# A change to a kernel

A Trainium2 kernel in raw Bass. Each change is traced through the code before it is run; then its result is given, and at the end why.

## The inputs

From the reference program:

~~~python
D_MODEL = 1024
BATCH = 1
SEQ = 128
DEPTH = 4
DEC_BATCH = 1
DEC_SEQ = 256
PAST_LEN = 128
GRID_W = 64
N_MIXERS = 3
N_ATTN_LAYERS = (DEPTH + 2) // 3
N_POOL_LAYERS = (DEPTH + 1) // 3
N_RET_LAYERS = DEPTH // 3
HEAD_DIM = 128
N_HEADS = D_MODEL // HEAD_DIM
N_KV_HEADS = 2
Q_BLOCK = 128
ROPE_THETA = 10000.0
POOL_WINDOWS = (2, 4, 8, 16)
POOL_GROUP = D_MODEL // 4
RET_HEADS = 8
RET_DK = D_MODEL // RET_HEADS
RET_DV = 2 * RET_DK
RET_CHUNK = 128
N_GROUPS = 4
EXPERTS_PER_GROUP = 4
N_EXPERTS = N_GROUPS * EXPERTS_PER_GROUP
D_EXPERT = 256
TOP_K_IN_GROUP = 2
EPS = 1e-6
kernel_name = 'hybrid_diffusion_trunk_step'
~~~

The reference program's inputs, by name, type and shape:

~~~text
x_prompt: float32 [1, 128, 1024]
x_sample: float32 [1, 256, 1024]
cache_k: float32 [1, 2, 128, 2, 128]
cache_v: float32 [1, 2, 128, 2, 128]
state_ret: float32 [1, 1, 2, 8, 128, 256]
c: float32 [1, 1024]
c_ctx: float32 [1024]
norm1: float32 [4, 1024]
norm2: float32 [4, 1024]
w_ada: float32 [4, 1024, 6144]
b_ada: float32 [4, 6144]
attn_w_qkv: float32 [2, 1024, 1536]
attn_q_norm: float32 [2, 128]
attn_k_norm: float32 [2, 128]
attn_w_o: float32 [2, 1024, 1024]
pool_w: float32 [1, 4, 256, 256]
pool_scale: float32 [1, 1024]
ret_w_in: float32 [1, 1024, 6144]
ret_decay_logit: float32 [1, 2, 8]
ret_norm: float32 [1, 2048]
ret_w_out: float32 [1, 2048, 1024]
moe_w_router_g: float32 [4, 1024, 4]
moe_b_router_g: float32 [4, 4]
moe_w_router_e: float32 [4, 1024, 16]
moe_b_router_e: float32 [4, 16]
moe_w_gate: float32 [4, 16, 1024, 256]
moe_w_up: float32 [4, 16, 1024, 256]
moe_w_down: float32 [4, 16, 256, 1024]
norm_f: float32 [1024]
~~~

## The kernel

This version passes the check below. Parts that the changes do not touch are left out, as marked.

~~~python
from contextlib import ExitStack
import numpy as np
D = 1024
KD = D // 128
SEQ, DEC, PAST = 128, 256, 128
TILES = (SEQ + DEC) // 128
T = TILES * 128
COND = (0, 1, 1)
DEPTH = 4
HEADS, KV, HD = 8, 2, 128
NQKV = (HEADS + 2 * KV) * HD
NQK = HEADS + KV
RH, RK, RV = 8, 128, 256
GROUPS, PER = 4, 4
EXPERTS = GROUPS * PER
FE = 256
CAP = 64
SLOTS = 2 * CAP
# ... lines 19 to 24 left out
EPS = 1e-6
# ... lines 26 to 31 left out
def shape_constants():
    p = np.arange(128, dtype=np.float32)
    ident = np.eye(128, dtype=np.float32)
# ... lines 35 to 50 left out
    scale = np.float32(RK ** -0.5)
# ... lines 52 to 59 left out
    rope = np.stack([np.stack([cos, cos], 2), np.stack([-sin, sin], 2)], 1).reshape(2, 128, 2 * 128)
    rope = np.ascontiguousarray(rope.transpose(1, 0, 2))
# ... lines 62 to 67 left out
def build_trunk(nc, A, O, depth=DEPTH):
    import concourse.bass as bass
    from concourse import mybir
    F, R, I32 = mybir.dt.float32, mybir.dt.float32r, mybir.dt.int32
    ALU, ACT, AX = mybir.AluOpType, mybir.ActivationFunctionType, mybir.AxisListType
    ds = bass.ds
    PE, V, S, G = nc.tensor, nc.vector, nc.scalar, nc.gpsimd
    size = lambda shape: 4 * int(np.prod(shape))
# ... lines 76 to 81 left out
    def keep(name, shape, dt=F):
        return place(name, shape, dt)[0]
# ... lines 84 to 88 left out
    dn_ring = [keep(f"down_weights{i}", [2, D]) for i in range(4)]
    dn2_at = dn_at + 2 * size([2, D])
    gate_bc = keep("gate_bc", [2, D])
    tmp_at = top[0]
    tmp = keep("residual_term", [2, 512])
    mraw = keep("ada_raw", [DEPTH, 48, 2])
    mods = keep("mods", [48, 2])
    kb = keep("const_base", [3 * 128 + 2 + 4 + QUADS - 1 + 64 + STEPS + EXPERTS * EXPERTS + UNITS + 2 * EXPERTS])
    vecs = keep("vector_rows", [3, 128])
    vT = keep("vectors", [96 + 192])
    cond32 = keep("cond_columns", [KD, 32])
    wr = keep("router_weights", [DEPTH, KD, 32])
    rb = keep("router_bias", [DEPTH, 20])
# ... lines 102 to 107 stand in the diff
    unit_ids = keep("unit_experts", [DEPTH, UNITS], I32)
# ... lines 109 to 115 stand in the diff
    def region(*items, start=base):
        out, at = [], start
        for name, shape, *dt in items:
            t, at = place(name, shape, *(dt or [F]), at=at)
# ... lines 120 to 129 stand in the diff
    (oT, qT), _ = region(("oT", [HEADS, T]), ("qT", [HEADS, T]))
    (hp, win_a, win_b, icnt), _ = region(("h_padded", [KD, PW]), ("win_a", [2, PW]), ("win_b", [2, PW]),
                                         ("inv_count", [4, PW]), start=mix0)
    (uT,), dn_end = region(("pool_u", [KD, PW]), start=dn2_at)
    assert dn_end <= dn2_at + 2 * size([2, D])
    (yTo, rMT), dn_end = region(("yT_odd", [RH, T]), ("ret_mask", [RH, 128]), start=dn2_at)
# ... lines 136 to 147 stand in the diff
    assert dn_end <= dn_at + 2 * size([2, D])
    (yTe,), _ = region(("yT_even", [RH, T]))
    (hlo,), _ = region(("h_lo", [TILES, D], R))
# ... lines 151 to 158 stand in the diff
                                   start=mod_at)
    assert hg_end <= mod_at + size([4, D])
    (ofin,), _ = region(("y_final", [TILES, D]), start=mix0)
    y_rows = nc.dram_tensor("y_by_slot", (EXPERTS * CAP + UNITS * SUB, D), F, kind="Internal").ap()
    ident, tri, iota = kb[:, 0:128], kb[:, 128:256], kb[:, 256:384]
# ... lines 164 to 173 left out
    ps = [nc.alloc_psum_tensor(f"bank{i}", [128, 512], F) for i in range(8)]
    sems = {}
    def sem(name):
        if name not in sems:
            sems[name] = nc.alloc_semaphore(name)
        return sems[name]
# ... lines 180 to 223 left out
        CREDIT.update(ret_in_sb=1, ret_gate_sb=1, ret_yT_sb=1, ret_O_ps=1, state_stored=16)
# ... lines 225 to 228 left out
    def atleast(eng, name, n):
        eng.wait_ge(sem(name), n + CREDIT.get(name, 0))
# ... lines 231 to 282 left out
        for half in range(2):
# ... lines 284 to 291 left out
    def _(sp):
# ... lines 293 to 326 left out
        for l in range(depth):
# ... lines 328 to 338 left out
            if l % 3 == 2:
# ... lines 340 to 353 left out
                sp.wait_ge(sem("ret_y"), RH)
# ... lines 355 to 415 left out
            sp.dma_start(dst, ofin[:, t, :]).then_inc(sem("stored"), 16)
        sp.wait_ge(sem("stored"), 16 * TILES)
# ... lines 418 to 429 stand in the diff
            last = PE.matmul(ps[bank][:, q * 128:(q + 1) * 128],
# ... lines 431 to 445 stand in the diff
        for kk in range(2):
            for g in range(4):
# ... lines 448 to 482 left out
    def pe_attention(pe, l):
        f, a = first_panel["mix", l], l // 3
        def turn(heads, banks):
            for h in heads:
                b = ps[banks[h % len(banks)]]
                done = NQK * a + h
                if h - heads[0] >= len(banks):
                    pe.wait_ge(sem("qkT_sb"), done + 1 - len(banks))
                for t in range(TILES):
                    last = PE.transpose(b[:, t * 128:(t + 1) * 128], qkv[:, t, h * HD:(h + 1) * HD], ident)
                if h >= HEADS:
                    last = PE.transpose(b[:, 384:512], ckv[:, 0, (h - HEADS) * HD:(h - HEADS + 1) * HD], ident)
                last.then_inc(sem("qkT_ps"), 1)
# ... lines 496 to 499 left out
        pe.wait_ge(sem("hT_dve"), KD // 2 * (2 * l + 1))
        pe.wait_ge(sem("hT_act"), KD // 2 * (2 * l + 1))
        for i in range(3):
            panel_landed(pe, f + i)
            if i == 1 and l:
                pe.wait_ge(sem("gate_bc"), 4 * (2 * l + 1))
            if i == 2:
                pe.wait_ge(sem("qkv_sb"), 9 * a + 3)
            for t in range(TILES):
                pe_project(pe, f + i, t, KD, lambda k, t: hT[:, k, t * 128:(t + 1) * 128], (0, 4, 0)[i] + t)
                if l or i or t:
                    ada_turn(FIRST_ADA + 3 * i + t)
# ... lines 512 to 521 stand in the diff
        turn(range(0, HEADS), (4, 5, 6))
        if l == 0:
# ... lines 524 to 532 stand in the diff
        pe.wait_ge(sem("qk_ready"), 3 * TILES * (a + 1))
        turn(range(HEADS, NQK), (0, 1))
        pe.wait_ge(sem("qkT_sb"), NQK * (a + 1))
        def scores(h):
# ... lines 537 to 539 left out
            PE.matmul(ps[b0][:, 0:128], qT[:, h, 0:128], kT[:, g, 0:128], start=True, stop=True)
            PE.matmul(ps[b0][:, 128:512], qT[:, h, 128:256], kT[:, g, 128:512], start=True, stop=True)
            PE.matmul(ps[b0 + 1][:, 0:384], qT[:, h, 256:384], kT[:, g, 128:512], start=True, stop=True)\
# ... lines 543 to 588 left out
        if l == 0:
            pe_static_columns(pe, STATIC_ADA - 1)
# ... lines 591 to 598 stand in the diff
            for t in range(TILES):
# ... lines 600 to 606 left out
    def pe_retention(pe, l):
        f = first_panel["mix", l]
# ... lines 609 to 616 stand in the diff
                pe.wait_ge(sem(f"ada_landed{2 + j}"), 48 * (STATIC_ADA // 2) + 48 * h)
# ... lines 618 to 646 left out
        def mix(h):
# ... lines 648 to 671 left out
            pe.wait_ge(sem("ret_state_out"), h + 1)
            PE.matmul(ps[5][:, 0:256], rST[:, 2, :], rv[:, 2, :], start=True, stop=False)
            PE.matmul(ps[5][:, 0:256], rqf[:, 1, :], rs1[:, 0, :], start=False, stop=False)
            PE.matmul(ps[5][:, 0:256], rqb[:, 1, :], rs0[:, 1, :], start=False, stop=True).then_inc(sem("ret_O_ps"), 1)
# ... lines 676 to 697 left out
        for half in range(2):
# ... lines 699 to 709 left out
    def pe_route(pe, l):
        n = 2 * l + 1
        pe.wait_ge(sem("hT_dve"), KD // 2 * (n + 1))
        pe.wait_ge(sem("hT_act"), KD // 2 * (n + 1))
        pe.wait_ge(sem("router_pad"), 1)
        pe.wait_ge(sem("router_landed"), 64 * DEPTH)
        for kk in range(2):
            for g in range(4):
# ... lines 718 to 728 stand in the diff
            PE.matmul(ps[2][:, t * 16:(t + 1) * 16], tri, asg[:, t, :], start=True, stop=t == 0)
            for u in range(t):
                PE.matmul(ps[2][:, t * 16:(t + 1) * 16], ones[:], asg[:, u, :], start=False, stop=u == t - 1)
# ... lines 732 to 738 stand in the diff
                last = PE.matmul(ps[half][:], Pm[:, j, t, :], part[:, t, half * 512:half * 512 + 512],
                                 start=t == 0 and n == 0, stop=t == TILES - 1 and n == 1)
        last.then_inc(sem(signal), 1)
    def pe_gathered_T(pe, signal):
        for k in range(KD):
            last = PE.transpose(ps[k // 4][:, (k % 4) * 128:(k % 4) * 128 + 128],
                                hgt[:].rearrange("p (c k) -> p k c", k=KD)[:, k, :], ident)
# ... lines 746 to 801 left out
        for half in range(2):
# ... lines 803 to 821 left out
        for half in range(2):
# ... lines 823 to 833 left out
    def _(pe):
        pe.wait_ge(sem("vec_landed"), 32)
        pe.wait_ge(sem("const_landed"), 16)
        for a in range(3):
            last = PE.transpose(ps[0][:, a * 96:(a + 1) * 96], vecs[0:96, a, :], ident[0:96, 0:96])
# ... lines 839 to 844 left out
        for l in range(depth):
# ... lines 846 to 859 stand in the diff
                pe_row(pe, l, q)
# ... lines 861 to 864 left out
        pe.wait_ge(sem("rstd"), TILES * (2 * depth + 1))
        for half in range(2):
            for q in range(4):
                last = PE.matmul(ps[4 + half][:, q * 128:(q + 1) * 128],
                                 vT[:, 72 + 4 * half + q:73 + 4 * half + q].broadcast_to([128, 128]), ident,
# ... lines 870 to 878 left out
    def _(dve):
        step = Order(dve, "dve_step")
# ... lines 881 to 898 left out
        def ada_mod(l, idx, p, bank=4):
            atleast(dve, "ada_col", idx + 1)
# ... lines 901 to 916 stand in the diff
                    last = V.tensor_scalar(hT_out(l, sub, k, c), src, mod_col(1 + 3 * sub, k, c),
                                           mod_col(3 * sub, k, c), ALU.mult, ALU.add)
                last.then_inc(sem("hT_dve"), 1)
        def residual(l, order):
            b = prj_base[l] + (3 * TILES if l % 3 == 0 else 0)
            dve.wait_ge(sem("gate_bc"), 4 * (2 * l + 1))
            for m in range(2 * TILES):
# ... lines 924 to 929 left out
                V.tensor_tensor(tmp[:, m % 2, :], ps[3 * half + t][:], gate_bc[:, COND[t], half * 512:half * 512 + 512],
                                ALU.mult).then_inc(sem("mix_term"), 1)
        def attention(l):
# ... lines 933 to 937 left out
            for i, (h0, h1) in enumerate(((0, 4), (4, 8), (8, NQK))):
# ... lines 939 to 949 left out
                for t in range(TILES):
# ... lines 951 to 966 left out
                    V.tensor_tensor(qkv[:, t, o], qkv[:, t, o], ropet[:, o], ALU.add).then_inc(sem("qk_ready"), 1)
# ... lines 968 to 971 left out
            def maxima(h):
# ... lines 973 to 978 left out
                V.tensor_scalar(mx[:, 2 + h % 2, :], mx[:, h % 2, :], -float(HD) ** -0.5, None, ALU.mult).then_inc(sem("neg_max"), 1)
# ... lines 980 to 995 left out
        def pool(l):
            dve.wait_ge(sem("pool_pads"), 1)
            dve.wait_ge(sem("hT_dve"), KD // 2 * (2 * l + 1))
            dve.wait_ge(sem("hT_act"), KD // 2 * (2 * l + 1))
            dve.wait_ge(sem("count_landed"), 16)
            for g, win in enumerate(WINDOWS):
# ... lines 1002 to 1012 left out
                V.tensor_tensor(uT[:, 2 * g:2 * g + 2, PAD:PW - PAD], dst[:, :, PAD:PW - PAD],
                                hp[:, 2 * g:2 * g + 2, PAD:PW - PAD], ALU.subtract).then_inc(sem("pool_u"), 1)
                dve.wait_ge(sem("pool_u"), g + 1)
        def decay_tables():
# ... lines 1017 to 1033 left out
            for h in range(RH):
# ... lines 1035 to 1037 left out
                V.tensor_tensor(rMT[:, h, :], rMT[:, h, :], rof[:, h % 2, 0:128], ALU.add).then_inc(sem("mask_done"), 1)
        def retention(l):
            decay_tables()
            dve.wait_ge(sem("mask_exp"), 2 * RH + 1)
            dve.wait_ge(sem("mask_done"), RH)
            with dve.Fori(0, RH) as h:
                step.enter(h, 5)
                dve.wait_ge(sem("ret_qkv"), h + 1)
                V.tensor_copy(rqkv[:, 1, :], ps[1][:]).then_inc(sem("ret_in_sb"), 1)
# ... lines 1047 to 1052 left out
                V.tensor_copy(rqT[:], ps[5][:, 0:T]).then_inc(sem("ret_T_sb"), 1)
# ... lines 1054 to 1082 left out
                V.tensor_tensor(rof[:], rof[:], rg[:], ALU.mult).then_inc(sem("ret_y"), 1)
# ... lines 1084 to 1094 left out
        def route(l):
# ... lines 1096 to 1123 left out
            for t in range(TILES):
                last = V.tensor_tensor(asg[:, t, :].rearrange("p (g e) -> p g e", g=4),
# ... lines 1126 to 1135 stand in the diff
        counted, excl = rt[:, 480:544], rt[:, 544:560]
        def units(l):
# ... lines 1138 to 1148 left out
            step(V.tensor_tensor(excl, incl, nov, ALU.subtract))
# ... lines 1150 to 1158 left out
            step(V.tensor_tensor(uprod, b(excl), numbers, ALU.is_gt))
            step(V.tensor_tensor(ue[:], ue[:], uprod, ALU.subtract))
# ... lines 1161 to 1166 stand in the diff
            step(V.tensor_reduce(rank_u[:, t, :], uprod, AX.X, ALU.add))
            step(V.tensor_tensor(rank_u[:, t, :], rank_u[:, t, :], first, ALU.subtract))
# ... lines 1169 to 1178 left out
        def token_slots(l):
# ... lines 1180 to 1195 left out
            step(last)
            for i, oh in enumerate((oh1, oh2)):
# ... lines 1198 to 1213 stand in the diff
                last = V.tensor_tensor(Pm[:, j, t, :].rearrange("p (s c) -> p s c", s=units_n),
                                       iota[:, 0:width].unsqueeze(1).broadcast_to([128, units_n, width]),
# ... lines 1216 to 1237 left out
        def row(l, q):
# ... lines 1239 to 1244 left out
            V.tensor_tensor(act[:], ps[2][:, FE:2 * FE], silu[:], ALU.mult).then_inc(sem("row_act"), 1)
# ... lines 1246 to 1248 left out
        def more(n, p):
# ... lines 1250 to 1252 left out
            V.tensor_tensor(act[:], ps[2][:, FE:2 * FE], silu[:], ALU.mult).then_inc(sem("o_act"), 1)
        def combine(l):
            for t in range(TILES):
# ... lines 1256 to 1258 left out
                term = V.tensor_tensor(ytok[:, 1, t, :], ytok[:, 1, t, :], gate_bc[:, COND[t], :], ALU.mult)
# ... lines 1260 to 1264 left out
        dve.wait_ge(sem("vT_ps"), 1)
        V.memset(cond32[:], 0.0)
# ... lines 1267 to 1273 stand in the diff
                collect(0, 0, FIRST_ADA)
                finish_mods(0, (0, 1))
# ... lines 1276 to 1281 left out
            elif l % 3 == 1:
                pool(l)
            else:
                retention(l)
            residual(l, step)
# ... lines 1287 to 1296 stand in the diff
            units(l)
            shares(l)
            for q in range(ROWS):
# ... lines 1300 to 1302 left out
                elif q <= TILES:
                    unit_ranks(q - 1)
            more_quads(dve, more, passes, l)
            dve.wait_ge(sem("gate_bc"), 4 * (2 * l + 2))
# ... lines 1307 to 1313 stand in the diff
            for half in range(2):
                o = slice(half * 512, half * 512 + 512)
                last = V.scalar_tensor_tensor(ofin[:, t, o], x[:, t, o], rstd[:, t:t + 1], ps[4 + half][:], ALU.mult, ALU.mult)
            last.then_inc(sem("final_ready"), 1)
    @block.scalar
    def _(act_e):
        e = act_e
        step = Order(e, "act_step")
        def sum_squares(n):
            if n == 0:
                e.wait_ge(sem("x_landed"), 32)
            if n:
                e.wait_ge(sem("msq"), TILES * n)
            for t in range(TILES):
                if n % 2:
# ... lines 1329 to 1348 stand in the diff
                for c, src in enumerate((ps[k % 4][:, 0:128], ps[k % 4][:, 128:T])):
# ... lines 1350 to 1366 stand in the diff
            S.activation(mpan[:], ps[bank][:, 0:ADA_N], ACT.Copy).then_inc(sem("ada_evac"), 1)
        def attention(l):
            a = l // 3
            e.dma_start(ckv[:, 0, :], A["cache_k"][0, a].rearrange("s h d -> s (h d)")).then_inc(sem("cache_landed"), 16)
            e.dma_start(ckv[:, 1, :], A["cache_v"][0, a].rearrange("s h d -> s (h d)")).then_inc(sem("cache_landed"), 16)
            e.dma_start(gqk[:, 0, :], A["attn_q_norm"][a:a + 1, :].broadcast_to([128, HD])).then_inc(sem("attn_landed"), 16)
            e.dma_start(gqk[:, 1, :], A["attn_k_norm"][a:a + 1, :].broadcast_to([128, HD])).then_inc(sem("attn_landed"), 16)
            e.dma_start(rope[:], A["k_rope"]).then_inc(sem("attn_landed"), 32)
            def panel_rows(i):
                for t in range(TILES):
                    e.wait_ge(sem("proj_done"), prj_base[l] + 3 * i + t + 1)
                    S.activation(qkv[:, t, i * 512:(i + 1) * 512], ps[(0, 4, 0)[i] + t][:], ACT.Copy).then_inc(sem("qkv_sb"), 1)
                    if l == 0:
# ... lines 1380 to 1388 stand in the diff
                    e.dma_start(y_rows[SLOTS * (ROWS + p):SLOTS * (ROWS + p + 1), :], tmp[:].rearrange("p a n -> p (a n)"))\
                        .then_inc(sem("zeros_stored"), 16)
# ... lines 1391 to 1398 stand in the diff
                if h < HEADS:
                    S.activation(qT[:, h, :], b[:, 0:T], ACT.Copy).then_inc(sem("qkT_sb"), 1)
                else:
                    S.activation(kT[:, h - HEADS, 0:128], b[:, 0:128], ACT.Copy)
                    S.activation(kT[:, h - HEADS, 128:256], b[:, 384:512], ACT.Copy)
                    S.activation(kT[:, h - HEADS, 256:512], b[:, 128:384], ACT.Copy).then_inc(sem("qkT_sb"), 1)
            e.dma_start(O["new_cache_k"][0, a].rearrange("s h d -> s (h d)"), qkv[:, 0, HEADS * HD:NQK * HD])\
                .then_inc(sem("cache_stored"), 16)
            e.dma_start(O["new_cache_v"][0, a].rearrange("s h d -> s (h d)"), qkv[:, 0, NQK * HD:])\
                .then_inc(sem("cache_stored"), 16)
            def soft(h):
# ... lines 1410 to 1414 left out
                for u, (src, lo, hi) in enumerate(units):
                    S.activation(prob[:, h % 2, lo:hi], src, ACT.Exp, bias=stat[:, 6 + 3 * (h % 2) + u:7 + 3 * (h % 2) + u],
                                 scale=float(HD) ** -0.5, accum_out=stat[:, 12 + 3 * (h % 2) + u:13 + 3 * (h % 2) + u])\
                        .then_inc(sem("prob"), 1)
            def probs_T(h):
# ... lines 1420 to 1423 left out
                S.activation(probT[:, h % 2, 0:512], ps[4][:], ACT.Copy).then_inc(sem("probT_sb"), 1)
                e.wait_ge(sem("probT_ps"), 2 * n + 2)
                S.activation(probT[:, h % 2, 512:896], ps[5][:, 0:384], ACT.Copy).then_inc(sem("probT_sb"), 1)
# ... lines 1427 to 1429 left out
            for h in range(HEADS):
# ... lines 1431 to 1439 left out
                S.activation(oT[:, h, :], ps[6][:, 0:T], ACT.Copy).then_inc(sem("oT_sb"), 1)
                if l == 0:
                    ada_copy(20 + 3 * h, 7)
            if l == 0:
                for idx in range(42, STATIC_ADA):
# ... lines 1445 to 1451 stand in the diff
            e.wait_ge(sem("decay_in"), 1)
            S.activation(rsm[:, 32:48], rsm[:, 16:32], ACT.Exp).then_inc(sem("decay_exp"), 1)
            e.wait_ge(sem("log_decay"), 1)
            lgc = lambda d, h: rsm[:, 96 + 8 * d + h:97 + 8 * d + h]
            for h in range(RH):
                if h >= 2:
                    e.wait_ge(sem("mask_done"), h - 1)
                S.activation(rMT[:, h, :], kret[:, 0:128], ACT.Exp, scale=lgc(0, h)).then_inc(sem("mask_exp"), 1)
                S.activation(rof[:, h % 2, 0:128], kret[:, 256:384], ACT.Exp, scale=lgc(1, h)).then_inc(sem("mask_exp"), 1)
                S.activation(rdf[:, h, :], kret[:, 512:640], ACT.Exp, scale=lgc(0, h))
                S.activation(rdb[:, h, :], kret[:, 640:768], ACT.Exp, scale=lgc(1, h))
            S.activation(rsm[:, 112:120], rsm[:, 96:104], ACT.Exp, scale=kret[:, 768:769])
            S.activation(rsm[:, 120:128], rsm[:, 104:112], ACT.Exp, scale=kret[:, 769:770])
            S.activation(rsm[:, 128:144], rsm[:, 96:112], ACT.Exp, scale=128.0).then_inc(sem("mask_exp"), 1)
            st_in, st_out = A["state_ret"], O["new_state_ret"]
            e.wait_ge(sem("mask_done"), RH)
            with e.Fori(0, RH) as h:
                atleast(e, "ret_O_ps", h)
                e.dma_start(rs0[:], st_in[0, 0, :, ds(h, 1)].rearrange("a o k v -> k (a o) v")).then_inc(sem("state_in"), 16)
                e.wait_ge(sem("ret_qkv"), h + 1)
                for t in (0, 2):
                    S.activation(rqkv[:, t, :], ps[t][:], ACT.Copy).then_inc(sem("ret_in_sb"), 1)
                e.wait_ge(sem("ret_gate"), h + 1)
                S.activation(rg[:, 0:2, :], ps[3][:].rearrange("p (t v) -> p t v", t=2), ACT.Silu)
                S.activation(rg[:, 2, :], ps[4][:, 0:256], ACT.Silu).then_inc(sem("ret_gate_sb"), 1)
                e.wait_ge(sem("ret_T_ps"), h + 1)
                S.activation(rkT[:], ps[6][:, 0:T], ACT.Copy).then_inc(sem("ret_T_sb"), 1)
                e.wait_ge(sem("ret_U_ps"), h + 1)
                atleast(e, "state_stored", 16 * h)
                S.activation(rso[:], ps[5][:].rearrange("p (a v) -> p a v", a=2), ACT.Copy).then_inc(sem("ret_state_out"), 1)
                e.wait_ge(sem("ret_state_out"), h + 1)
                e.dma_start(st_out[0, 0, :, ds(h, 1)].rearrange("a o k v -> k (a o) v"), rso[:]).then_inc(sem("state_stored"), 16)
# ... lines 1484 to 1486 left out
                for c in range(2):
                    e.wait_ge(sem("ret_yT_ps"), 2 * h + c + 1)
                    S.activation((yTe, yTo)[c][:, ds(h, 1), :].rearrange("p o t -> p (o t)"), ps[6 - c][:, 0:T], ACT.Copy)\
                        .then_inc(sem("ret_yT_sb"), 1)
        def route(l):
# ... lines 1492 to 1501 stand in the diff
            n = ROWS * l + q
            e.wait_ge(sem("row_gather"), 2 * n + 1)
            if n:
                e.wait_ge(sem("row_hT"), n)
            S.activation(hgt[:, 0:512], ps[0][:], ACT.Copy).then_inc(sem("row_hgt_act"), 1)
        def row_turned(l, q):
# ... lines 1508 to 1511 left out
            S.activation(hg[:, q % 2, 0:4, :], ps[0][:].rearrange("p (k s) -> p k s", k=4), ACT.Copy).then_inc(sem("row_hg_act"), 1)
        def row(l, q):
# ... lines 1514 to 1517 left out
            S.activation(silu[:], ps[2][:, 0:FE], ACT.Silu).then_inc(sem("row_silu"), 1)
# ... lines 1519 to 1523 left out
            S.activation(actT[:], ps[3][:, 0:256].rearrange("p (c s) -> p c s", c=2), ACT.Copy).then_inc(sem("row_actT_sb"), 1)
            if rows_of(l, q):
                e.wait_ge(sem(f"y_stored{par}"), 16 * rows_of(l, q))
            for half in range(2):
                e.wait_ge(sem("row_down"), 2 * n + half + 1)
                S.activation(ybuf[:, par, half * 512:half * 512 + 512], ps[6 + half][:], ACT.Copy).then_inc(sem("row_y"), 1)
# ... lines 1530 to 1532 left out
            e.dma_start(y_rows[SLOTS * q:SLOTS * q + SLOTS, :], ybuf[:, par, :]).then_inc(sem(f"y_stored{par}"), 16)
        def more(n, p):
            atleast(e, "o_gather", 2 * n + 2)
            S.activation(hgt[:, 0:512], ps[0][:], ACT.Copy)
            S.activation(hgt[:, 512:1024], ps[1][:], ACT.Copy).then_inc(sem("o_hgt"), 1)
            atleast(e, "o_hT", n + 1)
            S.activation(hg[:, 1, 0:4, :], ps[0][:].rearrange("p (k s) -> p k s", k=4), ACT.Copy)
            S.activation(hg[:, 1, 4:8, :], ps[1][:].rearrange("p (k s) -> p k s", k=4), ACT.Copy).then_inc(sem("o_hg"), 1)
            atleast(e, "o_gateup", n + 1)
            S.activation(silu[:], ps[2][:, 0:FE], ACT.Silu).then_inc(sem("o_silu"), 1)
            atleast(e, "o_actT", n + 1)
            S.activation(actT[:], ps[3][:, 0:256].rearrange("p (c s) -> p c s", c=2), ACT.Copy).then_inc(sem("o_actT_sb"), 1)
            atleast(e, "o_down", n + 1)
            S.activation(ybuf[:, 1, 0:512], ps[6][:], ACT.Copy)
            S.activation(ybuf[:, 1, 512:1024], ps[7][:], ACT.Copy).then_inc(sem("o_y"), 1)
            atleast(e, "o_y", n + 1)
            e.dma_start(y_rows[ds(SLOTS * ROWS + SLOTS * p, SLOTS), :], ybuf[:, 1, :]).then_inc(sem("o_stored"), 16)
            atleast(e, "o_stored", 16 * n + 16)
        def scale_rows(l):
            for t in range(TILES):
                e.wait_ge(sem(f"y_gathered{t}"), 32 * (l + 1))
                S.activation(ytok[:, 0, t, :], ytok[:, 0, t, :], ACT.Copy, scale=rt[:, 403 + t:404 + t]).then_inc(sem("y_scaled"), 1)
# ... lines 1555 to 1568 left out
        for l in range(depth):
            norm(l, 0)
            if l:
                gate(2 * l)
            if l % 3 == 0:
# ... lines 1574 to 1582 stand in the diff
            row_gathered(l, 0)
            row_turned(l, 0)
# ... lines 1585 to 1593 left out
    def _(pool):
        for name, c in CREDIT.items():
            pool.sem_inc(sem(name), c)
        def inverse_root(n):
            for t in range(TILES):
                pool.wait_ge(sem("msq"), TILES * n + t + 1)
                G.tensor_tensor(rstd[:, t:t + 1], msq[:, t:t + 1], hpow[:, 0:1], ALU.pow).then_inc(sem("rstd"), 1)
        def combine(l):
# ... lines 1602 to 1609 left out
            for t in range(TILES - 1):
                pool.wait_ge(sem("moe_term"), (TILES - 1) * l + t + 1)
                G.tensor_tensor(x[:, t, :], x[:, t, :], ytok[:, 1, t, :], ALU.add).then_inc(sem(f"moe_added{t}"), 1)
        G.memset(wr[:, :, :, 20:32], 0.0).then_inc(sem("router_pad"), 1)
        G.memset(tmp[:], 0.0).then_inc(sem("zeros"), 1)
        pool.wait_ge(sem("const_landed"), 16)
        for l in range(depth):
# ... lines 1617 to 1623 left out
            elif l % 3 == 1:
                for lo, hi in ((0, POFF[0]), (POFF[0] + SEQ, POFF[1]), (POFF[1] + DEC, PW)):
                    last = G.memset(hp[:, :, lo:hi], 0.0)
                last.then_inc(sem("pool_pads"), 1)
            else:
                with pool.Fori(0, RH) as h:
                    pool.wait_ge(sem("ret_var"), h + 1)
                    G.tensor_tensor(rsm[:, 176:179], rsm[:, 172:175], hpow[:, 0:3], ALU.pow).then_inc(sem("ret_rstd"), 1)
            for m in range(2 * TILES):
                half, t = m // TILES, m % TILES
                o = slice(half * 512, half * 512 + 512)
# ... lines 1635 to 1643 stand in the diff
_INS = ["x_prompt", "x_sample", "cache_k", "cache_v", "state_ret", "w_ada", "b_ada", "attn_w_qkv", "attn_q_norm",
        "attn_k_norm", "attn_w_o", "pool_w", "ret_w_in", "ret_decay_logit", "ret_norm", "ret_w_out",
        "moe_w_router_g", "moe_b_router_g", "moe_w_router_e", "moe_b_router_e", "moe_w_gate", "moe_w_up", "moe_w_down"]
_OUTS = {"y_prompt": (1, SEQ, D), "y_sample": (1, DEC, D), "new_cache_k": (1, 2, SEQ, KV, HD),
         "new_cache_v": (1, 2, SEQ, KV, HD), "new_state_ret": (1, 1, 2, RH, RK, RV)}
# ... lines 1649 to 1666 left out
~~~

## The check

Each version is built for the chip and then run in the instruction-level simulator with its race detector on. The run must end, and the outputs must be finite and agree with the reference within bounds. A version can fail by a data race, a semaphore race, a deadlock, NaN or inf, wrong values, a read of memory that it has not written, or a refusal by the build. The simulator fills memory that was never written with NaN and refuses most reads of bytes that still belong to an earlier tile. The race detector takes semaphore waits and drains, with what follows from them, as order. Queue order serves between TensorE's matmuls and transposes, except in the row-tile case below; on another engine it does not order a compute instruction's write after an earlier compute instruction's read, whatever the distance. It also counts as data races, when nothing orders them, two engines on one PSUM bank and 32-partition quadrant, reads included; two matmuls from different row tiles of one tiling mode into one bank and quadrant; and two Pool instructions in which different Q7 cores both read or both write the same 16 partitions, the cores being counted from each operand's start partition. A wait on an engine's compute instruction covers its earlier compute instructions. Most reads of SBUF or PSUM bytes last written under another tensor's name are refused, padding included.

## Change 1, to the kernel above

~~~diff
--- before.py
+++ after.py
@@ -102,6 +102,7 @@
     mpan = keep("ada_panel_rows", [ADA_N])
     ssq = keep("sum_squares", [4])
     msq = keep("mean_squares", [4])
+    diag = keep("rstd_diagonal", [TILES, 128])
     rstd = keep("rstd", [4])
     rankm = keep("rank_in_expert", [TILES, EXPERTS])
     extra = keep("more_quads", [2 * DEPTH], I32)
@@ -109,7 +110,7 @@
     slot_of_token = keep("slot_of_token", [2, TILES], I32)
     ones = keep("ones", [128])
     mod_at = top[0]
-    mod_bc = keep("mod_bc", [4, D])
+    keep("gather_place", [4, D])
     lpart = keep("logit_parts", [T])
     rt = keep("route_scratch", [640])
     base = top[0]
@@ -120,10 +121,11 @@
             out.append(t)
         assert at <= nc.sbuf_usable_end, (at, nc.sbuf_usable_end)
         return out, at
-    (xn, hT), mix0 = region(("xn", [TILES, D]), ("hT", [KD, T]))
-    (qkv, kT, ckv, rope, gqk, stat), att0 = region(
+    (sqx, _, _, hT), mix0 = region(("squares", [D]), ("unused", [D]), ("unused2", [D]), ("hT", [KD, T]))
+    (qkv, kT, ckv, rope), att0 = region(
         ("qkv", [TILES, NQKV]), ("kT", [KV, 512]), ("cache_rows", [2, KV * HD]), ("rope_tab", [2, 256]),
-        ("qk_gain", [2, HD]), ("attn_stat", [96]), start=mix0)
+        start=mix0)
+    (gqk, stat), _ = region(("qk_gain", [2, HD]), ("attn_stat", [96]), start=mod_at)
     (prob, probT), dn_end = region(("prob", [2, 896]), ("probT", [2, 896]), start=dn2_at)
     assert dn_end <= dn2_at + 2 * size([2, D])
     (sqv, ropet), _ = region(("qk_sq", [NQK * HD]), ("rope_t", [NQK * HD]), start=dn2_at)
@@ -136,12 +138,12 @@
     assert dn_end <= dn2_at + 2 * size([2, D])
     (rqT, rkT), tmp_end = region(("ret_qT", [T]), ("ret_kT", [T]), start=tmp_at)
     assert tmp_end <= tmp_at + size([2, 512])
-    (rqkv, rg, rkd, rqf, rqb, rST, rs0, rs1, rso, rof, kret,
-     rsm), _ = region(
+    (rqkv, rg, rkd, rqf, rqb, rST, rs0, rs1, rso, rof, kret), _ = region(
         ("ret_qkv_sb", [TILES, 512]), ("ret_gate", [TILES, RV]), ("ret_k_decayed", [4, RK]),
         ("ret_q_fwd", [2, 128]), ("ret_q_bwd", [2, 128]), ("ret_scoresT", [TILES, 128]),
         ("ret_state_in", [2, RV]), ("ret_state_mid", [2, RV]), ("ret_state_out", [2, RV]),
-        ("ret_o", [TILES, RV]), ("k_ret_sb", [6 * 128 + 2]), ("ret_small", [192]), start=mix0)
+        ("ret_o", [TILES, RV]), ("k_ret_sb", [6 * 128 + 2]), start=mix0)
+    (rsm,), _ = region(("ret_small", [192]), start=mod_at)
     rq, rk, rv = rqkv[:, :, 0:RK], rqkv[:, :, RK:2 * RK], rqkv[:, :, 2 * RK:512]
     (rnorm, rdf, rdb), dn_end = region(("ret_gain", [RH, RV]), ("ret_dec_f", [RH, 128]), ("ret_dec_b", [RH, 128]),
                                        start=dn_at)
@@ -151,8 +153,8 @@
     (ybuf, ue, rank_u), y_end = region(("y_rows", [2, D]), ("unit_expert_hot", [UNITS, EXPERTS]), ("unit_rank", [TILES, UNITS]),
                                        start=base + size([TILES, D]))
     assert y_end <= mix0
-    (htok, hhi, silu, act, actT), _ = region(
-        ("h_tok", [TILES, D]), ("h_hi", [TILES, D], R), ("silu", [FE]), ("act", [FE]), ("actT", [2, SLOTS]), start=mix0)
+    (silu, act, actT, hhi), _ = region(("silu", [FE]), ("act", [FE]), ("actT", [2, SLOTS]), ("h_hi", [TILES, D], R),
+                                       start=mix0 + size([TILES, D]) - size([4, FE]))
     (ytok,), _ = region(("y_of_token", [2, TILES, D]), start=mix0)
     uprod = lpart[:, 0:UNITS * EXPERTS].rearrange("p (u e) -> p u e", e=EXPERTS)
     (hgt, hg, Pm), hg_end = region(("h_gathered", [D]), ("hT_gathered", [2, KD, SLOTS]), ("P", [2, TILES, SLOTS], R),
@@ -418,12 +420,18 @@
         sp.wait_ge(sem("cache_stored"), 32 * ((depth + 2) // 3))
         atleast(sp, "state_stored", 16 * RH)
     def pe_norm(pe, n):
-        pe.wait_ge(sem("xn_ready"), TILES * (n + 1))
-        for k in range(KD):
-            if k >= 4:
-                pe.wait_ge(sem(("hT_dve", "hT_act")[k % 2]), KD // 2 * n + (k - 4) // 2 + 1)
-            for t in range(TILES):
-                last = PE.transpose(ps[k % 4][:, t * 128:(t + 1) * 128], xn[:, t, k * 128:(k + 1) * 128], ident)
+        def turn(t, k):
+            return PE.matmul(ps[k % 4][:, t * 128:(t + 1) * 128], x[:, t, k * 128:(k + 1) * 128], diag[:, t, :], start=True, stop=True)
+        for t in range(TILES):
+            pe.wait_ge(sem("diag"), TILES * n + t + 1)
+            for k in range(4):
+                last = turn(t, k)
+                if t == TILES - 1:
+                    last.then_inc(sem("hT_ps"), 1)
+        for k in range(4, KD):
+            pe.wait_ge(sem(("hT_dve", "hT_act")[k % 2]), KD // 2 * n + (k - 4) // 2 + 1)
+            for t in range(TILES):
+                last = turn(t, k)
             last.then_inc(sem("hT_ps"), 1)
     def pe_broadcast(bank, v, c, half):
         for q in range(4):
@@ -431,15 +439,10 @@
                              mods[:, v * KD + 4 * half + q, c:c + 1].broadcast_to([128, 128]), ident,
                              start=True, stop=True)
         return last
-    def pe_gate_bc(pe, n, v, bank0=4):
+    def pe_gate_bc(pe, n, v, banks):
         for c in range(2):
             for half in range(2):
-                pe_broadcast(bank0 + 2 * c + half, v, c, half).then_inc(sem("gate_ps"), 1)
-    def pe_mod_bc(pe, l, bank0=4):
-        for i in range(8):
-            if i >= 4:
-                pe.wait_ge(sem("mod_bc"), 8 * l + i - 3)
-            pe_broadcast(bank0 + i % 4, (4, 3)[i // 4], (i // 2) % 2, i % 2).then_inc(sem("mod_ps"), 1)
+                pe_broadcast(banks[2 * c + half], v, c, half).then_inc(sem("gate_ps"), 1)
     def pe_ada_product(pe, idx, src, bank=4):
         atleast(pe, "ada_evac", idx)
         atleast(pe, "ada_mod", idx)
@@ -512,10 +515,7 @@
                 else:
                     pe_static_product(pe, FIRST_ADA)
         pe.wait_ge(sem("qkv_sb"), 9 * a + 6)
-        if l:
-            pe_mod_bc(pe, l)
-            pe.wait_ge(sem("mod_bc"), 8 * (l + 1))
-        else:
+        if l == 0:
             ada_turn(15)
         pe.wait_ge(sem("cache_landed"), 32 * (a + 1))
         pe.wait_ge(sem("qk_ready"), 3 * TILES * a + 2 * TILES)
@@ -524,9 +524,7 @@
             pe_static_columns(pe, 15)
             pe.wait_ge(sem("mods_ready"), 2)
             pe.wait_ge(sem("qkv_sb"), 9 * a + 9)
-            pe_mod_bc(pe, l, 0)
-            pe.wait_ge(sem("mod_bc"), 8)
-            pe_gate_bc(pe, 0, 2, 0)
+            pe_gate_bc(pe, 0, 2, (0, 1, 2, 3))
             pe.wait_ge(sem("gate_bc"), 4)
             pe_static_product(pe, 16)
             ada_turn(17)
@@ -591,8 +589,6 @@
     def pe_pool(pe, l):
         f = first_panel["mix", l]
         pe.wait_ge(sem("gate_bc"), 4 * (2 * l + 1))
-        pe_mod_bc(pe, l)
-        pe.wait_ge(sem("mod_bc"), 8 * (l + 1))
         panel_landed(pe, f)
         for half in range(2):
             pe.wait_ge(sem("pool_u"), 2 * half + 2)
@@ -609,8 +605,6 @@
         pe.wait_ge(sem("hT_dve"), KD // 2 * (2 * l + 1))
         pe.wait_ge(sem("hT_act"), KD // 2 * (2 * l + 1))
         pe.wait_ge(sem("gate_bc"), 4 * (2 * l + 1))
-        pe_mod_bc(pe, l)
-        pe.wait_ge(sem("mod_bc"), 8 * (l + 1))
         def ada_steps(h):
             idx = (l + 1) * ADA_P + 2 * h
             def product(j):
@@ -718,11 +712,20 @@
                 last = PE.matmul(ps[2][32 * g:32 * g + 32, 0:T], wr[:, l, 2 * g + kk, :], hT[:, 2 * g + kk, :],
                                  start=kk == 0, stop=kk == 1)
         last.then_inc(sem("logit_parts_ps"), 1)
+        def tokens(m):
+            half, t = divmod(m, TILES)
+            for k in range(4):
+                last = PE.transpose(ps[(0, 1, 4, 5, 6, 7)[m]][:, k * 128:(k + 1) * 128],
+                                    hT[:, 4 * half + k, t * 128:(t + 1) * 128], ident)
+            last.then_inc(sem("h_tokens"), 1)
+        for m in range(TILES):
+            tokens(m)
         pe.wait_ge(sem("logit_parts"), l + 1)
         for t in range(TILES):
             last = PE.matmul(ps[3][:, t * 20:(t + 1) * 20], lpart[:, t * 128:(t + 1) * 128], quad[:, 0:20], start=True, stop=True)
         last.then_inc(sem("logits"), 1)
-        pe_gate_bc(pe, n, 5)
+        for m in range(TILES, 2 * TILES):
+            tokens(m)
         pe.wait_ge(sem("assigned"), l + 1)
         asg = rt[:, 96:96 + TILES * EXPERTS].rearrange("p (t e) -> p t e", t=TILES)
         for t in range(TILES):
@@ -732,7 +735,6 @@
         for t in range(TILES):
             last = PE.matmul(ps[2][:, 48:64], ones[:], asg[:, t, :], start=t == 0, stop=t == TILES - 1)
         last.then_inc(sem("ranks"), 1)
-        pe.wait_ge(sem("gate_bc"), 4 * (n + 1))
     def pe_gather(pe, j, half, signal):
         for t in range(TILES):
             for n, part in enumerate((hhi, hlo)):
@@ -846,14 +848,18 @@
             pe.wait_ge(sem("mods_ready"), l + 2 if l else 1)
             pe_norm(pe, 2 * l)
             if l:
-                pe_gate_bc(pe, 2 * l, 2)
+                pe_gate_bc(pe, 2 * l, 2, (4, 5, 6, 7))
             (pe_attention, pe_pool, pe_retention)[l % 3](pe, l)
             if l == 0:
                 atleast(pe, "ada_mod", STATIC_ADA)
+            pe.wait_ge(sem("mix_term"), 6 * l + 3)
+            pe_gate_bc(pe, 2 * l + 1, 5, (0, 1, 2, 6))
+            pe.wait_ge(sem("gate_bc"), 4 * (2 * l + 2))
             pe_norm(pe, 2 * l + 1)
             pe_route(pe, l)
-            pe.wait_ge(sem("h_lo"), TILES * (l + 1))
+            pe.wait_ge(sem("h_lo"), 2 * TILES * l + TILES)
             pe_row_gather(pe, l, 0, 0)
+            pe.wait_ge(sem("h_lo"), 2 * TILES * (l + 1))
             pe_row_gather(pe, l, 0, 1)
             pe_row_T(pe, l, 0)
             for q in range(ROWS):
@@ -901,16 +907,16 @@
             V.tensor_tensor(mraw[:, l, ds(3 * p, 3), :], ps[bank][:, ADA_N:ADA_N + 6].rearrange("q (c o) -> q c o", c=3),
                             biasT[:, ds(l * 48 + 3 * p, 3)].unsqueeze(2).broadcast_to([128, 3, 2]), ALU.add)\
                 .then_inc(sem("ada_mod"), 1)
-        def mean_square(n):
+        def diagonals(n):
             for t in range(TILES):
                 dve.wait_ge(sem("ssq"), TILES * n + t + 1)
                 V.tensor_scalar(msq[:, t:t + 1], ssq[:, t:t + 1], 1.0 / D, EPS, ALU.mult, ALU.add).then_inc(sem("msq"), 1)
+                dve.wait_ge(sem("rstd"), TILES * n + t + 1)
+                V.tensor_scalar(diag[:, t, :], ident, rstd[:, t:t + 1], None, ALU.mult).then_inc(sem("diag"), 1)
         def norm(l, sub):
             n = 2 * l + sub
             if n:
-                mean_square(n)
-            if sub == 1:
-                token_major(l, 0)
+                diagonals(n)
             for k in range(0, KD, 2):
                 dve.wait_ge(sem("hT_ps"), KD * n + k + 1)
                 for c, src in enumerate((ps[k % 4][:, 0:128], ps[k % 4][:, 128:T])):
@@ -1126,10 +1132,10 @@
                                        ohg[:, t, :].unsqueeze(2).broadcast_to([128, 4, 4]),
                                        les2[:, t, :].unsqueeze(1).broadcast_to([128, 4, 4]), ALU.mult)
             last.then_inc(sem("assigned"), 1)
-            dve.wait_ge(sem("h_hi"), TILES * (l + 1))
-            V.tensor_tensor(hlo[:, 2, :], htok[:, 2, :], hhi[:, 2, :].bitcast(F), ALU.subtract).then_inc(sem("h_lo"), 1)
             step(V.tensor_tensor(ein[:, :, 0:4], lg[:, :, 0:4], b4(gmax), ALU.subtract))
             V.tensor_tensor(ein[:, :, 4], m2, m1, ALU.subtract).then_inc(sem("route_exp_in"), 1)
+            for m in range(TILES):
+                low_part(l, m)
             dve.wait_ge(sem("ranks"), l + 1)
             step(V.scalar_tensor_tensor(rk16, ps[2][:, 0:48].rearrange("p (t e) -> p t e", t=TILES), 1.0, asg, ALU.add, ALU.mult))
             step(V.tensor_scalar(rankm[:], rk16, -1.0, None, ALU.add))
@@ -1161,6 +1167,11 @@
             step(V.tensor_tensor(uprod, ue[:], b(excl), ALU.mult))
             step(V.tensor_reduce(first, uprod, AX.X, ALU.add))
             step(V.scalar_tensor_tensor(first, first, -float(SUB), unit_first, ALU.mult, ALU.add))
+        def low_part(l, m):
+            half, t = divmod(m, TILES)
+            o = slice(half * 512, half * 512 + 512)
+            dve.wait_ge(sem("h_hi"), 2 * TILES * l + m + 1)
+            V.tensor_tensor(hlo[:, t, o], ps[(0, 1, 4, 5, 6, 7)[m]][:], hhi[:, t, o].bitcast(F), ALU.subtract).then_inc(sem("h_lo"), 1)
         def unit_ranks(t):
             first = rt[:, 600:600 + UNITS]
             step(V.tensor_tensor(uprod, ue[:], rankm[:, t, :].unsqueeze(1).broadcast_to([128, UNITS, EXPERTS]), ALU.mult))
@@ -1198,16 +1209,6 @@
                 step(V.tensor_tensor(les2, oh, les, ALU.mult))
                 step(V.tensor_reduce(picked[:, i, :], les2, AX.X, ALU.add))
             V.tensor_copy(slot_of_token[:], picked).then_inc(sem("slots_known"), 1)
-        def token_major(l, t):
-            if t == 0:
-                if l % 3 == 0:
-                    dve.wait_ge(sem("cache_stored"), 32 * (l // 3 + 1))
-                elif l % 3 == 2:
-                    atleast(dve, "state_stored", 16 * RH)
-                dve.wait_ge(sem("mod_bc"), 8 * (l + 1))
-            dve.wait_ge(sem("xn_ready"), TILES * (2 * l + 1) + t + 1)
-            step(V.tensor_tensor(htok[:, t, :], xn[:, t, :], mod_bc[:, COND[t], :], ALU.mult))
-            V.tensor_tensor(htok[:, t, :], htok[:, t, :], mod_bc[:, 2 + COND[t], :], ALU.add).then_inc(sem("h_tok"), 1)
         def place(j, table, u, units_n, signal):
             width = SLOTS // units_n
             for t in range(TILES):
@@ -1267,7 +1268,7 @@
         V.memset(ones[:], 1.0)
         V.tensor_copy(vT[:], ps[0][:, 0:288]).then_inc(sem("vT_sb"), 1)
         dve.wait_ge(sem("vT_sb"), 1)
-        mean_square(0)
+        diagonals(0)
         passes = []
         for l in range(depth):
             if l == 0:
@@ -1287,10 +1288,10 @@
             if l == 0:
                 collect(2, 0, ADA_P)
             norm(l, 1)
-            token_major(l, 1)
-            token_major(l, 2)
             route(l)
             row_place(l, 0)
+            for m in range(TILES, 2 * TILES):
+                low_part(l, m)
             step(V.tensor_copy(counted, ps[2][:, 0:64]))
             row_gathered(l, 0)
             row_turned(l, 0)
@@ -1307,7 +1308,9 @@
             dve.wait_ge(sem("mix_added"), 6 * (l + 1))
             combine(l)
         n = 2 * depth
-        mean_square(n)
+        for t in range(TILES):
+            dve.wait_ge(sem("ssq"), TILES * n + t + 1)
+            V.tensor_scalar(msq[:, t:t + 1], ssq[:, t:t + 1], 1.0 / D, EPS, ALU.mult, ALU.add).then_inc(sem("msq"), 1)
         dve.wait_ge(sem("rstd"), TILES * (n + 1))
         dve.wait_ge(sem("normf_ps"), 1)
         for t in range(TILES):
@@ -1329,20 +1332,16 @@
                     e.wait_ge(sem("mix_added"), 6 * (n // 2) + TILES + t + 1)
                 elif n:
                     e.wait_ge(sem(f"moe_added{t}"), n // 2)
-                squares = xn[:, t, :] if n % 2 == 0 else \
+                squares = sqx[:] if n % 2 == 0 else \
                     (kT.rearrange("p g s -> p (g s)"), hp[:, 0:4].rearrange("p k s -> p (k s)"),
                      rqkv[:, 0:2].rearrange("p t n -> p (t n)"))[n // 2 % 3][:, 0:D]
-                if n % 2 and t:
+                if t:
                     e.wait_ge(sem("ssq"), TILES * n + t)
                 S.activation(squares, x[:, t, :], ACT.Square, accum_out=ssq[:, t:t + 1]).then_inc(sem("ssq"), 1)
         def norm(l, sub):
             n = 2 * l + sub
             if n:
                 sum_squares(n)
-            e.wait_ge(sem("ssq"), TILES * (n + 1))
-            for t in range(TILES):
-                e.wait_ge(sem("rstd"), TILES * n + t + 1)
-                S.activation(xn[:, t, :], x[:, t, :], ACT.Copy, scale=rstd[:, t:t + 1]).then_inc(sem("xn_ready"), 1)
             e.wait_ge(sem("mods_ready"), l + 2 if n else 1)
             for k in range(1, KD, 2):
                 e.wait_ge(sem("hT_ps"), KD * n + k + 1)
@@ -1350,17 +1349,12 @@
                     last = S.activation(hT_out(l, sub, k, c), src, ACT.Identity, bias=mod_col(3 * sub, k, c),
                                         scale=mod_col(1 + 3 * sub, k, c))
                 last.then_inc(sem("hT_act"), 1)
-        def gate(n, bank0=4):
+        def gate(n, banks=(4, 5, 6, 7)):
             for c in range(2):
                 for half in range(2):
                     e.wait_ge(sem("gate_ps"), 4 * n + 2 * c + half + 1)
-                    S.activation(gate_bc[:, c, half * 512:half * 512 + 512], ps[bank0 + 2 * c + half][:], ACT.Copy)\
+                    S.activation(gate_bc[:, c, half * 512:half * 512 + 512], ps[banks[2 * c + half]][:], ACT.Copy)\
                         .then_inc(sem("gate_bc"), 1)
-        def mod_copies(l, bank0=4):
-            for i in range(8):
-                e.wait_ge(sem("mod_ps"), 8 * l + i + 1)
-                S.activation(mod_bc[:, i // 2, (i % 2) * 512:(i % 2) * 512 + 512], ps[bank0 + i % 4][:], ACT.Copy)\
-                    .then_inc(sem("mod_bc"), 1)
         def ada_copy(idx, bank=4):
             e.wait_ge(sem("ada_product"), idx + 1)
             atleast(e, "ada_col", idx)
@@ -1380,9 +1374,7 @@
                         ada_copy(FIRST_ADA + 3 * i + t, 7)
             for i in range(3):
                 panel_rows(i)
-            if l:
-                mod_copies(l)
-            else:
+            if l == 0:
                 ada_copy(15, 7)
                 e.wait_ge(sem("zeros"), 1)
                 for p in range(QUADS - 1):
@@ -1391,8 +1383,7 @@
             for h in range(NQK):
                 b = ps[4 + h % 3] if h < HEADS else ps[h % 2]
                 if h == HEADS and l == 0:
-                    mod_copies(l, 0)
-                    gate(0, 0)
+                    gate(0, (0, 1, 2, 3))
                     ada_copy(16, 7)
                     ada_copy(17, 7)
                 e.wait_ge(sem("qkT_ps"), NQK * a + h + 1)
@@ -1445,7 +1436,6 @@
                     ada_copy(idx, 7)
         def retention(l):
             kr = A["k_ret"]
-            mod_copies(l)
             e.dma_start(kret[:], kr).then_inc(sem("ret_const"), 16)
             e.dma_start(rsm[:, 0:16], A["ret_decay_logit"].rearrange("l a h -> l (a h)").broadcast_to([128, 16])).then_inc(sem("ret_const"), 16)
             e.dma_start(rnorm[:].rearrange("p h v -> p (h v)"), A["ret_norm"].broadcast_to([128, RH * RV])).then_inc(sem("ret_const"), 16)
@@ -1492,10 +1482,10 @@
             n = 2 * l + 1
             e.wait_ge(sem("logit_parts_ps"), l + 1)
             S.activation(lpart[:], ps[2][:, 0:T], ACT.Copy).then_inc(sem("logit_parts"), 1)
-            for t in range(TILES):
-                e.wait_ge(sem("h_tok"), TILES * l + t + 1)
-                S.activation(hhi[:, t, :], htok[:, t, :], ACT.Copy).then_inc(sem("h_hi"), 1)
-            gate(n)
+            for m in range(2 * TILES):
+                half, t = divmod(m, TILES)
+                e.wait_ge(sem("h_tokens"), 2 * TILES * l + m + 1)
+                S.activation(hhi[:, t, half * 512:half * 512 + 512], ps[(0, 1, 4, 5, 6, 7)[m]][:], ACT.Copy).then_inc(sem("h_hi"), 1)
             e.wait_ge(sem("route_exp_in"), l + 1)
             S.activation(rt[:, 385:400], rt[:, 370:385], ACT.Exp).then_inc(sem("route_exp"), 1)
         def row_gathered(l, q):
@@ -1574,9 +1564,10 @@
                 attention(l)
             elif l % 3 == 1:
                 e.dma_start(icnt[:], A["k_cnt"].rearrange("(o g) w -> o g w", o=1).broadcast_to([128, 4, PW])).then_inc(sem("count_landed"), 16)
-                mod_copies(l)
             else:
                 retention(l)
+            e.wait_ge(sem("mix_term"), 6 * (l + 1))
+            gate(2 * l + 1, (0, 1, 2, 6))
             norm(l, 1)
             route(l)
             S.preload_act_table(ACT.Silu)
@@ -1635,9 +1626,6 @@
                 pool.wait_ge(sem("mix_term"), 6 * l + m + 1)
                 G.tensor_tensor(x[:, t, o], x[:, t, o], tmp[:, m % 2, :], ALU.add).then_inc(sem("mix_added"), 1)
             inverse_root(2 * l + 1)
-            for t in range(2):
-                pool.wait_ge(sem("h_hi"), TILES * l + t + 1)
-                G.tensor_tensor(hlo[:, t, :], htok[:, t, :], hhi[:, t, :].bitcast(F), ALU.subtract).then_inc(sem("h_lo"), 1)
             combine(l)
         inverse_root(2 * depth)
     ctx.close()
~~~

### Trace

**Step 1. Hunks in order.**
- Allocation: `diag` [3,128] is added and `mod_bc` becomes `gather_place`.
- Regions: `xn` becomes `sqx` plus two unused names. `gqk`, `stat` and `rsm` move to `mod_at`. `htok` goes, and `silu, act, actT, hhi` start at `mix0 + size([TILES, D]) - size([4, FE])`.
- `pe_norm`: transposes of `xn` become matmuls of `x` by `diag`, banks 0-3.
- `pe_gate_bc` takes a bank list; `pe_mod_bc` and its waits go from attention, pool and retention.
- `pe_route`: `tokens(m)` transposes `hT` into banks 0,1,4,5,6,7; the second gate moves ahead of the norm, banks 0,1,2,6.
- PE main: `h_lo` now counts 6 per layer.
- DVE: `diagonals`, `low_part`; `token_major` is removed with its `cache_stored`, `state_stored` and `mod_bc` waits.
- ACT: squares into `sqx`, no `xn`, gate moved, `h_hi` counts 6 per layer, `mod_copies` gone.
- Pool: no `hlo` work.

**Step 2. Space.** `diag` adds 1536 bytes. The retention region loses `rsm`'s 768 bytes, attention loses 1024 + 384, and the expert region ends lower. Net growth is small and the total cannot be formed from the printed lines.

**Step 3. Norm arithmetic and order.** `PE.matmul(ps, x[:, t, k..], diag[:, t, :])` gives x.T times diag(rstd), [128 columns, 128 tokens], fp32 into a PSUM slice of 512 bytes. It is legal and has the right value. Trip n=0: ACT squares t=0, `ssq` 1, DVE `msq` 1, Pool `rstd` 1, DVE `diag` 1, PE writes k=0..3. Bank 0 was last read by the `vT` copy, and DVE waits `vT_sb` before `diagonals(0)`. DVE reads `ident` after `vT_ps`, which follows PE's `const_landed` wait. For n=3, t=1, the values are `ssq` 11, `msq` 11, `rstd` 11, `diag` 11; no engine waits on a later one. Is `diag` overwritten while PE still reads it for n-1? DVE meets `logit_parts`-dependent and later PE signals in between, so k=7 of the old norm is finished. On an even n, the banks' previous users are covered because `diag` comes after ACT's `ssq` and DVE's own earlier reads.

**Step 4. Moved gate.** PE waits `mix_term` 6l+3: the residual has read banks 0,1,2 (m=0..2 reads `ps[3 * half + t]`). Broadcasts go to 0,1,2,6 while DVE reads 3,4,5, so no bank is shared. ACT waits `mix_term` 6(l+1) before overwriting `gate_bc`, so the residual's reads are past. PE then waits `gate_bc` 4(2l+2) before `pe_norm`, which frees 0,1,2,6, and through ACT's wait 3,4,5. At l=0, are the columns for v=5 ready? `mods_ready` 2 comes after static panel 15; at three columns a panel (`ds(3 * p, 3)`) sixteen panels make 48, so v=5 is included. For l=3, `gate_ps` runs 28..32 in both engines' order. It closes on the counts.

**Step 5. Token transposes.** m=0: bank 0, k=0..3, from `hT[:, 0..3, 0:128]`; m=2: bank 4; m=5: bank 7, half 1, t=2. Banks 0,1 are free by the `hT_dve`/`hT_act` waits; 4,5,6 by `gate_bc`; bank 7 by ACT and DVE work ahead of `gate_bc` and `mix_term`, and at l=0 by PE's wait on `ada_mod`. ACT reads bank m, then DVE after `h_hi` 6l+m+1, so these two are ordered per bank. Gather half 0 writes bank 0 after `h_lo` 6l+3, half 1 after 6l+6. Each half's columns of `hhi` and `hlo` are written by then. PE issues m=3..5 before `assigned`, so ACT reaches `route_exp` and there is no cycle.

**Step 6. Is `hT` still intact for m=3..5?** `ybuf`, `ue` and `rank_u` lie over it at `base + size([TILES, D])`. `units(l)` follows `low_part` 3..5, whose `h_hi` requires `h_tokens` 6l+6. That closes it. `hlo` at `base` overlies `oT`/`yTe`, which the output projection finished reading before the residual's last term.

**Step 7. New places at `mod_at`.** `gqk`, `stat` and `rsm` overlie `hgt`, `hg`, `Pm`. Their DMAs are issued after an even norm, past the last layer's combine, and `Pm` is written only after the mixer ended. No conflict shows in the printed lines.

**Step 8. Waits removed with `token_major`.** Old lines were `dve.wait_ge(sem("cache_stored"), ...)` and `atleast(dve, "state_stored", 16 * RH)`, both ahead of `h_tok`, hence of `hhi`. What do the new placements overwrite?

Offsets from `mix0`: `silu` starts at 12288 - 4096 = 8192, `act` 9216, `actT` 10240, `hhi` 11264 to 23552.

Attention: the cache stores read `qkv[:, 0, 1024:1536]`, bytes 4096 to 6144. `hhi` and `silu` miss these. `ytok`, from byte 0, covers them later, and no printed wait on `cache_stored` precedes it except SP's at the end. The gather's issuing lines are left out.

Retention: `rqkv` 6144, `rg` to 9216, `rkd` to 11264, `rqf` to 12288, `rqb` to 13312, `rST` to 14848, `rs0` to 16896, `rs1` to 18944, `rso` 18944 to 20992. This lies inside `hhi`, at its offsets 7680 to 9728: tile 1 columns 896 up, and tile 2 columns 0 to 384.

**Step 9. Following `rso`.** ACT at h=7 does `atleast(e, "state_stored", 16 * h)`; with the credit of 16 this means seven stores, h=0..6, are complete. It then writes `rso` and issues `e.dma_start(st_out..., rso[:]).then_inc(sem("state_stored"), 16)`. Nothing printed waits for this eighth store until SP's `atleast(sp, "state_stored", 16 * RH)` at the end. ACT goes on through the left-out lines, `mix_term`, gate, norm, and in `route(2)` writes `hhi` at m=2 (t=2, half 0) over `rso[:]`, having waited only `h_tokens` 15.

Does some chain carry the store's completion? `h_tokens` comes from PE, from `hT`, `diag`, `ssq` and `mix_added`; these descend from compute and weight panels, none from the eighth store's increment of `state_stored`. Issue on ACT's own queue is not completion: the Trainium skill's DMA page says the ordering available is the full completion semaphore. An unseen wait in the left-out lines could close it, but the old DVE wait is the one that served this and it is deleted.

**Step 10. Weighing.** The norm, gate, token and bank changes close. What stands is a write of `hhi` by ACT at l=2 over `rso` bytes that the last state store may still read, with nothing printed ordering them; the detector goes by order, so timing does not excuse it. The cache rows under `ytok`, and later `hp`, are a second suspect, partly in lines left out; if it holds it would be met earlier, at l=0, with the same kind of failure. The forecast is a data race.

Verdict before the run: it fails with a data race (chance of passing: 14 in 100).

### Result

The version failed with a data race.

~~~text
RaceCondition: Single-core race (core 0)
WRITE(h_hi_133) without proper synchronization with prior op READ(ret_state_out_118) that updates state_stored to 144, but this WRITE only waited on state_stored >= 128. The prior op is SDMA packets on HWDGE queue of Activation (qActDynamicHW) engines 0,1,2,3,4,5,6,7,8,9,10,11,12,13,14,15 (#65 on engine 0).
Prior Instruction I-12001 : ACT DMACopy wait:S[ret_state_out]>=R[Activation_tmp_11977] out=[dt.float32@out_new_state_ret_set:R[Activation_tmp_11982][[256, 128], [262144, 2], [1, 256]], R64[Activation_bcreg1_lo:Activation_bcreg1_hi]] in=[dt.float32@ret_state_out_118_set:[[512, 128], [256, 2], [1, 256]], R64[Activation_bcreg1_lo:Activation_bcreg1_hi]] queue=qActDynamicHW mode=Copy oob_is_err=True cce_op=AluOpType.bypass single_packet=False ant_dge_precooked=True  update:S[state_stored]+=16
Current Instruction I-12070 : ACT Activation wait:S[h_tokens]>=15 out=[dt.float32r@h_hi_133_set+2048:[[3072, 128], [1, 512]]] in=[dt.float32@bank4_set:[[512, 128], [1, 512]], 0, 1, 0] func=ActivationFunctionType.Copy  update:S[h_hi]++1
~~~

## Trying a fix

Step 9 found it: the prior read is head 7's store from `rso`, which raises `state_stored` to 144 (credit 16 plus 8 × 16). The write of `hhi` with `h_tokens` >= 15 had waited only for 128. ACT, the writer, must wait for all `RH` stores.

~~~diff
--- before.py
+++ after.py
@@ -1483,4 +1483,6 @@
             e.wait_ge(sem("logit_parts_ps"), l + 1)
             S.activation(lpart[:], ps[2][:, 0:T], ACT.Copy).then_inc(sem("logit_parts"), 1)
+            if l % 3 == 2:
+                atleast(e, "state_stored", 16 * RH)
             for m in range(2 * TILES):
                 half, t = divmod(m, TILES)
~~~

The wait asks for 128 plus the credit of 16, the 144 of the message, before any `hhi` write of layer 2. All eight stores are issued earlier on ACT, so no cycle arises, and no space changes. Layer 0 passed its `ytok` writes over the cached rows without a report, so layer 3 likely does too. What remains is a fault hidden in layer 2's later part, layer 3 or the values. Chance of passing: 85 in 100.

The patched version passed the check.

The run confirms that the added wait cures the race and that no second fault trips the check; the patched version was not run on a chip. "ACT, the writer, must wait" is too strong: a wait on another engine ahead of `h_tokens` would also serve, as DVE's did ahead of `h_tok`. The wait also holds m=0 and m=1, whose bytes miss `rso`. Layer 3's `cache_stored` order was a guess at left-out lines.

## Why change 1 failed

An engine's write over bytes that a DMA reads must be ordered after that read. The DMA's full completion semaphore gives that order, as the Trainium skill's DMA page states, and issue on the writer's own queue does not. Before the change `hhi` covered `rso` too. `token_major` then waited `atleast(dve, "state_stored", 16 * RH)` ahead of `h_tok`, and ACT waited `h_tok`. On a chip. the hazard is the same: a late store could write new `hhi` bytes into `new_state_ret` (not run).

The trace in hindsight. The forecast was right, by the true cause. Step 9 decided it, and step 8's offsets recount correctly.

Step 10's second suspect, `ytok` over the cache rows, was not reported in either run. The patched version prints no new `cache_stored` wait for it. Likely the gather waits, in left-out lines, for row stores that follow the cache stores on ACT's queue: within one ring a later packet's write comes after an earlier packet's read. This needs the row stores to run on the same DMA engines as the cache stores, because nothing is ordered across engines.

Step 3's reason for the reuse of `diag`, signals that depend on `logit_parts`, holds only before an even norm, where DVE's printed `ranks` wait serves; before an odd norm the residual's printed `gate_bc` wait covers it. Step 7 is false in "overlie `hgt`, `hg`, `Pm`": `gqk` and `stat` end 1408 bytes from `mod_at` and `rsm` ends at 768, all inside the 4096 bytes of `hgt`. Its conclusion stands. Step 4 leans on left-out lines for `mods_ready`; step 9 admits the unseen lines after the store.

To carry over. When a change deletes a buffer or helper, list the DMA-completion waits that go with it, and check whether a remaining or new write covers bytes which such a DMA reads, or any access covers bytes which it writes, with no other order after the DMA. A wait inside a loop that lags one trip does not cover the last store.
